# A change to a kernel

A Trainium2 kernel in Tile for eight cores. Each change is traced through the code before it is run; then its result is given, and at the end why.

## The inputs

From the reference program:

~~~python
D_MODEL = 1024
BATCH = 1
SEQ = 512
DEPTH = 1
EPS = 1e-6
NEG_BIG = -1e30
LB_FLOOR = 1e-20
A_HEADS = 4
A_HEAD_DIM = 64
A_KV_LATENT = 128
IDX_HEADS = 4
IDX_DIM = 64
MAX_TOPK = 256
Q_BLOCK = 128
N_BUCKETS = 32
MAX_DISTANCE = 128
B_HEADS = 4
B_DK = 64
B_DV = 64
B_GATE_RANK = 16
B_GATE_TAU = 16.0
C_WIDTH = 256
C_BLOCKS = 4
C_CONV = 4
C_EXP = 8.0
D_HEADS = 4
D_DK = 64
D_DV = 64
CHUNK = 64
N_BRANCH = 4
D_FF = 4 * D_MODEL
IN_SPLITS = (
    A_HEADS * A_HEAD_DIM, A_KV_LATENT, IDX_HEADS * IDX_DIM, IDX_DIM, IDX_HEADS,
    B_HEADS * B_DK, B_HEADS * B_DK, B_HEADS * B_DV, B_GATE_RANK, B_HEADS * B_DV,
    C_WIDTH, C_WIDTH,
    D_HEADS * D_DK, D_HEADS * D_DK, D_HEADS * D_DV, D_HEADS * D_DV,
)
IN_COLS = sum(IN_SPLITS)
kernel_name = 'hybrid_dsa_gla_rglru_hgrn2_block'
_first_inputs = setup_float32
~~~

## The kernel

This version passes the check below.

~~~python
import math
from contextlib import ExitStack
import ml_dtypes
import numpy as np
import concourse.bass as bass
from concourse import mybir
ACT = mybir.ActivationFunctionType
ALU = mybir.AluOpType
AX = mybir.AxisListType.X
BF = mybir.dt.bfloat16
F32 = mybir.dt.float32
RG = [list(range(8))]
EIGHT = ("core_a", "core_b", "hbm")
NEG = -1e30
EPS = 1e-6
SMALL = [16, 4, 1, 8, 2]
SLOTS = [(256, 0, 0), (128, 0, 1), (64, 1, 0), (32, 1, 1), (16, 2, 0), (8, 2, 1), (4, 3, 0), (2, 3, 1), (1, 4, 0)]
def input_shard_spec():
    return {
        "norm2_g": (None, EIGHT),
        "w_br_a": (None, None, EIGHT),
        "w_br_b": (None, None, EIGHT),
        "w_br_c": (None, None, EIGHT),
        "w_br_d": (None, None, EIGHT),
        "w_out": (None, None, EIGHT),
        "w_ff1": (None, None, EIGHT),
        "w_ff2": (None, EIGHT, None),
    }
def _bucket_onehot():
    n = np.maximum(np.arange(8)[:, None] * 64 + 63 - np.arange(576)[None, :], 0)
    nf = np.maximum(n, 16).astype(np.float32)
    large = 16 + (np.log(nf / np.float32(16)) / np.float32(math.log(8.0)) * np.float32(16)).astype(np.int32)
    b = np.where(n < 16, n, np.minimum(large, 31))
    return (np.arange(32)[None, :, None] == b[:, None, :]).astype(ml_dtypes.bfloat16)
def _tables():
    q = np.arange(8)[:, None, None] * 64 + (63 - np.arange(128) % 64)[None, :, None]
    s = np.arange(512)[None, None, :]
    full = np.where(s <= q, s * -1e-20, NEG).astype(np.float32)
    top = np.concatenate([full[:, :64, :256], full[:, 64:, 256:]], axis=1)
    sel = np.zeros((8, 128, 8), np.float32)
    for c in range(8):
        b = float(c < 4)
        d = 1.0 - b
        sel[c] = [b, d, NEG if b else math.log(1e-20), 1 / 16 if b else 1.0, 0.125 * b + 0.5 * d, 0.5 * d, 0, 0]
    t = np.arange(128)[None, :]
    u = np.arange(128)[:, None]
    mats = [(u > t), (u <= t), np.ones((128, 128), bool)]
    for m in (64, 32, 16, 8, 4, 2, 1):
        same = (u // (2 * m)) == (t // (2 * m))
        ref = (t // (2 * m)) * 2 * m + m - 1
        mats.append(same & (((t <= ref) & (u > t) & (u <= ref)) | ((t > ref) & (u > ref) & (u <= t))))
    mats = np.stack(mats, axis=1).astype(ml_dtypes.bfloat16)
    j = np.arange(128)[:, None] % 32
    i = np.arange(32)[None, :]
    masks = [(j // (2 * m) == i // (2 * m)) & (j % (2 * m) < m) & (i % (2 * m) >= m) for m in SMALL]
    masks.append(j == i)
    masks = np.stack(masks, axis=1).astype(ml_dtypes.bfloat16)
    eye = np.eye(128, dtype=np.float32)
    stack = np.concatenate([np.eye(64), np.eye(64)], axis=0)
    stack = np.concatenate([stack, stack], axis=1).astype(np.float32)
    swap = np.roll(eye, 64, axis=1)
    k = np.arange(128)
    fold = (k[:, None] % 32 == k[None, :] % 32).astype(np.float32)
    consts = np.concatenate([stack, swap, fold], axis=1)
    half = [(k[:, None] // 64 == g) & (k[:, None] % 64 == k[None, :] % 64) for g in range(2)]
    rows = [(k[None, :] // 32 == c) & (k[:64, None] == 32 * h + k[None, :] % 32) for h in range(2) for c in range(4)]
    rows = np.concatenate(rows, axis=1).astype(ml_dtypes.bfloat16)
    eyes = np.concatenate([eye, 2 * eye] + half, axis=1).astype(ml_dtypes.bfloat16)
    cb = np.concatenate([mats.reshape(128, -1), masks.reshape(128, -1)], axis=1)
    return top, sel, cb, consts, eyes, rows
def kernel(tc, ins, outs):
    nc = tc.nc
    pid = nc.partition_id()
    with tc.sbuf_pool(name="sb", bufs=1) as sb, ExitStack() as st:
        _build(tc, nc, pid, ins, outs, sb, st)
def _build(tc, nc, pid, ins, outs, sb, st):
    pools = [sb]
    def T(shape, dt, name, main=False):
        return (sb if main else pools[-1]).tile(shape, dt, name=name)
    def push(name):
        stk = ExitStack()
        pools.append(stk.enter_context(tc.sbuf_pool(name=name, bufs=1, reuse_waits="tile")))
        return stk
    banks = ExitStack()
    psum = {n: banks.enter_context(tc.psum_pool(name="ps" + n, bufs=b)) for n, b in (("a", 3), ("g", 3), ("c", 1), ("h", 1))}
    def PS(shape=(128, 512), dt=F32, pool="a"):
        return psum[pool].tile(list(shape), dt, name="ps" + pool)
    def after(*ins_):
        stk = ExitStack()
        for i in ins_:
            stk.enter_context(tc.issue_after(i.ins))
        return stk
    V, S, G, TE = nc.vector, nc.scalar, nc.gpsimd, nc.tensor
    top_np, sel_np, cb_np, consts_np, eyes_np, rows_np = _tables()
    top_d = nc.inline_tensor(top_np, name="c_top")
    sel_d = nc.inline_tensor(sel_np, name="c_sel")
    cb_d = nc.inline_tensor(cb_np, name="c_cb")
    consts_d = nc.inline_tensor(consts_np, name="c_consts")
    rows_d = nc.inline_tensor(rows_np, name="c_rows")
    eyes_d = nc.inline_tensor(eyes_np, name="c_eyes")
    hot_d = nc.inline_tensor(_bucket_onehot(), name="c_hot")
    isd = pid // 4
    par = pid % 2
    tq = pid // 2
    h4 = pid % 4
    x = ins["x"][0]
    w_in = ins["w_in"][0]
    LN = "natural_log_exp_and_others"
    S.preload_act_table_set(LN)
    YC = T([128, 4, 2, 128], BF, "YC", True)
    YF = T([128, 8, 512], BF, "YF", True)
    YL = YF[0:64]
    YA = T([128, 2, 8, 64], BF, "YA", True)
    M = T([128, 8, 512], BF, "M", True)
    XG = T([128, 8, 512], BF, "XG", True)
    X1 = T([64, 8, 128], BF, "X1", True)
    quad = lambda t, h: t[:, 4 * h : 4 * h + 4, :].rearrange("p a (b f) -> p (a b) f", b=2)
    REC = [quad(M, 0), quad(M, 1)]
    FIN = [quad(YF, 0), quad(YF, 1)]
    early = push("early")
    pre = push("pre")
    xt = T([128, 4, 1024], BF, "xt")
    xs = T([128, 4, 1024], BF, "xs")
    for t in range(4):
        nc.sync.dma_start(out=xt[:, t, :], in_=x[128 * t : 128 * t + 128, :])
    pools.append(pools[1])
    eyes = T([128, 512], BF, "eyes", True)
    eye = eyes[:, 0:128]
    nc.gpsimd.dma_start(out=eyes[:], in_=eyes_d[:])
    rows = T([32, 128], BF, "rows")
    V.memset(rows[:], 0.0)
    n1 = T([8, 128], BF, "n1")
    nc.gpsimd.dma_start(out=n1[:], in_=ins["norm1_g"][0].rearrange("(k p) -> k p", p=128))
    sel = T([128, 8], F32, "sel", True)
    nc.gpsimd.dma_start(out=sel[:], in_=sel_d[bass.ds(pid, 1)].rearrange("a p f -> (a p) f"))
    hot = T([32, 576], BF, "hot")
    nc.gpsimd.dma_start(out=hot[:], in_=hot_d[bass.ds(pid, 1)].rearrange("a p f -> (a p) f"))
    relb = T([32, 4], BF, "relb")
    nc.gpsimd.dma_start(out=relb[:], in_=ins["rel_bias"][:, :])
    wgk2 = T([16, 64], BF, "wgk2")
    bgk = T([1, 64], BF, "bgk")
    nc.gpsimd.dma_start(out=wgk2[:], in_=ins["w_gk2"][0][:, bass.ds(h4 * 64, 64)])
    nc.gpsimd.dma_start(out=bgk[:], in_=ins["b_gk"][:, bass.ds(h4 * 64, 64)])
    nc.gpsimd.dma_start(out=rows[14:18, :], in_=ins["conv_w"][0][:, bass.ds(par * 128, 128)])
    for i, nm in enumerate(("conv_b", "b_rg_a", "b_rg_x", "lru_lambda")):
        nc.gpsimd.dma_start(out=rows[18 + i : 19 + i, :], in_=ins[nm][:, bass.ds(par * 128, 128)])
    nc.gpsimd.dma_start(out=rows[8:9, :], in_=ins["kv_norm_g"][:, :])
    nc.gpsimd.dma_start(out=rows[9:10, :], in_=ins["norm2_g"][:, :])
    nc.gpsimd.dma_start(out=rows[10:14, :], in_=ins["b_gate"][0].rearrange("(n d) -> n d", n=4)[:, bass.ds(pid * 128, 128)])
    def win(name, off, n):
        t = T([128, 8, n], BF, name)
        nc.sync.dma_start(out=t[:], in_=w_in[:, off if isinstance(off, slice) else bass.ds(off, n)].rearrange("(k p) d -> p k d", p=128))
        return t
    wAi = win("wAi", slice(384, 708), 324)
    consts = T([128, 384], F32, "consts", True)
    nc.sync.dma_start(out=consts[:], in_=consts_d[:])
    wlr = win("wlr", slice(1476, 1492), 16)
    wz = T([128, 8, 5, 64], BF, "wz")
    for slot, off in ((0, pid * 64 + 964 + isd * 1296), (2, pid * 64 + 708 + isd * 1296), (3, pid * 64 + 1492 + isd * 1280), (4, pid * 64 + 1220 + isd * 1296)):
        nc.sync.dma_start(out=wz[:, :, slot, :], in_=w_in[:, bass.ds(off, 64)].rearrange("(k p) d -> p k d", p=128))
    topm = T([128, 256], F32, "topm")
    nc.sync.dma_start(out=topm[:], in_=top_d[bass.ds(pid, 1)].rearrange("a p f -> (a p) f"))
    wck = win("wck", slice(256, 384), 128)
    cb = T([128, 10 * 128 + 6 * 32], BF, "cb")
    nc.sync.dma_start(out=cb[:], in_=cb_d[:])
    cmat = cb[:, 0:1280].rearrange("p (n t) -> p n t", n=10)
    masks = cb[:, 1280:1472].rearrange("p (n t) -> p n t", n=6)
    wcx = win("wcx", par * 128 + 1748, 128)
    wrg = {}
    for nm in ("w_rg_a", "w_rg_x"):
        t = T([128, 128], BF, nm)
        G.memset(t[:], 0.0)
        for i in range(2):
            nc.gpsimd.dma_start(
                out=t[64 * i : 64 * i + 64, 64 * i : 64 * i + 64],
                in_=ins[nm][0][bass.ds(par * 2 + i, 1)].rearrange("a i j -> (a i) j"),
            )
        wrg[nm] = t
    wAq = win("wAq", slice(0, 256), 256)
    wuk = T([64, 4, 128], BF, "wuk")
    nc.sync.dma_start(out=wuk[:], in_=ins["w_uk"][0].rearrange("h d c -> d h c"))
    wcy = win("wcy", par * 128 + 2004, 128)
    wg = T([128, 8, 4, 128], BF, "wg", True)
    for n in (1, 3, 0, 2):
        nc.sync.dma_start(
            out=wg[:, :, n, :], in_=ins["w_gate"][0][:, bass.ds(pid * 128 + n * 1024, 128)].rearrange("(k p) d -> p k d", p=128)
        )
    gpair = T([128, 2, 64], BF, "gpair")
    nc.sync.dma_start(out=gpair[:, 0, :], in_=ins["gla_norm_g"][0].partition_broadcast(128))
    nc.sync.dma_start(out=gpair[:, 1, :], in_=ins["hgrn_norm_g"][0].partition_broadcast(128))
    wuv = T([128, 4, 64], BF, "wuv")
    nc.sync.dma_start(out=wuv[:], in_=ins["w_uv"][0].rearrange("h c d -> c h d"))
    wba = T([128, 2, 128], BF, "wba", True)
    wbc = T([128, 2, 128], BF, "wbc", True)
    wbb = T([64, 4, 128], BF, "wbb", True)
    wbd = T([64, 4, 128], BF, "wbd", True)
    nc.sync.dma_start(out=wbc[:], in_=ins["w_br_c"][0].rearrange("(k p) d -> p k d", p=128))
    nc.sync.dma_start(out=wbb[:], in_=ins["w_br_b"][0].rearrange("(k p) d -> p k d", p=64))
    nc.sync.dma_start(out=wbd[:], in_=ins["w_br_d"][0].rearrange("(k p) d -> p k d", p=64))
    nc.sync.dma_start(out=wba[:], in_=ins["w_br_a"][0].rearrange("(k p) d -> p k d", p=128))
    wout = T([128, 8, 128], BF, "wout", True)
    nc.sync.dma_start(out=wout[:], in_=ins["w_out"][0].rearrange("(k p) d -> p k d", p=128))
    wf1 = T([128, 8, 512], BF, "wf1", True)
    nc.sync.dma_start(out=wf1[:], in_=ins["w_ff1"][0].rearrange("(k p) d -> p k d", p=128))
    wf2 = T([128, 4, 1024], BF, "wf2", True)
    nc.sync.dma_start(out=wf2[:], in_=ins["w_ff2"][0].rearrange("(k p) d -> p k d", p=128))
    gfin = T([128, 256], BF, "gfin", True)
    for c in range(4):
        nc.sync.dma_start(
            out=gfin[32 * c : 32 * c + 32, :], in_=ins["final_norm_g"][256 * c : 256 * c + 256].partition_broadcast(32)
        )
    rsel = T([64, 8, 128], BF, "rsel", True)
    nc.sync.dma_start(out=rsel[:].rearrange("p n m -> p (n m)"), in_=rows_d[:])
    epsb = T([128, 1], F32, "epsb", True)
    V.memset(epsb[:], EPS)
    halfs = T([128, 1], F32, "halfs", True)
    V.memset(halfs[:], -0.5)
    tinyb = T([128, 1], F32, "tinyb", True)
    V.memset(tinyb[:], 1e-18)
    ring = st.enter_context(
        tc.collective(
            replica_groups=RG,
            shared_outs=[YC[:], YF[:], YA[:], M[:], XG[:], X1[:]],
            sems=12,
        )
    )
    def send(cc, i, dst, src, **kw):
        inc = cc.remote_dma_broadcast_einops(dst, src, remote_sem=cc.sems[i], **kw)
        cc.wait_inc(cc.sems[i], inc, acquire=[dst])
    def rsqrt(out, ss, n, parts=128):
        S.activation(out, ss, ACT.Ln, bias=epsb[:parts, :], scale=1.0 / n)
        return S.activation(out, out, ACT.Exp, scale=-0.5)
    hand = ExitStack()
    hand.enter_context(tc.manual_schedule(engines={mybir.EngineType.PE}))
    zero = T([128, 512], BF, "zero", True)
    V.memset(zero[:], 0.0)
    def dum(n, w=512):
        for i in range(n):
            TE.matmul(idle[:, 0:w], zero[:, 0:128], zero[:, 0:w], start=True, stop=True)
    idle = PS(pool="h")
    dum(8)
    def mm8(out, lf, rf, n=8, last=True):
        for k in range(n):
            TE.matmul(out, lf(k), rf(k), start=(k == 0), stop=(last and k == n - 1))
    hk = lambda k: hT[:, k, :]
    ss = T([128, 4], F32, "ss")
    rs = T([128, 4], F32, "rs")
    junk = T([128, 1024], BF, "junk", True)
    junk2 = T([128, 1024], BF, "junk2")
    vec = T([128, 32], F32, "vec", True)
    vech = T([128, 32], F32, "vech", True)
    pts = [[PS([128, 4, 256], BF, "ag"[i]) for i in range(2)] for _ in range(2)]
    hT = T([128, 8, 512], BF, "hT")
    vn = T([128, 8], F32, "vn")
    def square(t):
        if t % 2:
            V.scalar_tensor_tensor(junk2[:], xt[:, t, :], 1.0, xt[:, t, :], ALU.mult, ALU.mult, accum_out=ss[:, t : t + 1])
        else:
            S.activation(junk[:], xt[:, t, :], ACT.Square, accum_out=ss[:, t : t + 1])
    def scaled(t):
        rsqrt(rs[:, t : t + 1], ss[:, t : t + 1], 1024)
        V.tensor_scalar(xs[:, t, :], xt[:, t, :], rs[:, t : t + 1], None, ALU.mult)
        trans(t)
    def trans(t):
        for k in range(8):
            TE.transpose(pts[t // 2][k // 4][:, k % 4, 128 * (t % 2) : 128 * (t % 2) + 128], xs[:, t, 128 * k : 128 * k + 128], eye)
    def evac(half):
        o = slice(256 * half, 256 * half + 256)
        for k in (0, 4, 1, 5, 2, 6, 3, 7):
            src = pts[half][k // 4][:, k % 4, :]
            if k >= 4:
                V.tensor_scalar(hT[:, k, o], src, vn[:, k : k + 1], None, ALU.mult)
            else:
                S.activation(hT[:, k, o], src, ACT.Copy, scale=vn[:, k : k + 1])
    with tc.manual_schedule(engines={mybir.EngineType.Activation, mybir.EngineType.DVE}):
        square(0)
        square(1)
        scaled(0)
        scaled(1)
        dum(2)
        square(2)
        square(3)
        scaled(2)
        pv = PS([128, 8], BF, "c")
        TE.transpose(pv[:], n1[:], eyes[:8, :8])
        rsqrt(rs[:, 3:4], ss[:, 3:4], 1024)
        V.tensor_scalar(xs[:, 3, :], xt[:, 3, :], rs[:, 3:4], None, ALU.mult)
        V.tensor_copy(vn[:], pv[:])
        evac(0)
        trans(3)
        dum(4)
        evac(1)
    hTo = T([128, 8, 64], BF, "hTo")
    l_hTo = V.tensor_copy(hTo[:, :, ::-1], hT[:, :, bass.ds(pid * 64, 64)])
    xown = T([128, 4, 128], BF, "xown", True)
    with after(l_hTo):
        V.tensor_copy(xown[:], xt[:, :, bass.ds(pid * 128, 128)])
    pre.close()
    mid = push("mid")
    p_ik = PS([64, 512])
    ko = (0, 4, 1, 5, 2, 6, 3, 7)
    mm8(p_ik[:], lambda k: wAi[:, ko[k], 256:320], lambda k: hT[:, ko[k], :])
    ikT = T([64, 512], BF, "ikT")
    S.activation(ikT[:], p_ik[:], ACT.Copy)
    p_iq = PS([64, 4, 64])
    for h in range(4):
        mm8(p_iq[:, h, :], lambda k: wAi[:, k, 64 * h : 64 + 64 * h], lambda k: hTo[:, k, :])
    iqT = T([64, 4, 64], BF, "iqT")
    V.tensor_copy(iqT[:], p_iq[:])
    p_iw = PS([128, 4])
    for g in range(2):
        mm8(p_iw[64 * g : 64 * g + 64, :], lambda k: hTo[:, k, :], lambda k: wAi[:, k, 320:324])
    iws = T([128, 2], F32, "iws")
    for g in range(2):
        V.tensor_scalar(iws[64 * g : 64 * g + 64, :], p_iw[64 * g : 64 * g + 64, g::2], 1.0 / 16, None, ALU.mult)
    wzf = lambda a: wz[:, :, a, :]
    p_wt = PS([16, 8, 128], BF, "g")
    for k in range(8):
        TE.transpose(p_wt[:, k, :], wlr[:, k, :], eye)
    wlrT = T([16, 8, 128], BF, "wlrT")
    S.activation(wlrT[:], p_wt[:], ACT.Copy)
    selw = T([128, 2, 128], F32, "selw")
    rel = T([128, 2, 512], F32, "rel")
    for p in range(2):
        V.tensor_scalar(selw[:, p, :], consts[:, 0:128], iws[:, p : p + 1], None, ALU.mult)
        ps = PS()
        TE.matmul(ps[:], iqT[:, 2 * p : 2 * p + 2, :].rearrange("d h r -> d (h r)"), ikT[:], start=True, stop=True)
        if p == 0:
            V.tensor_scalar(rel[:, p, :], ps[:], 0.0, None, ALU.max)
        else:
            S.activation(rel[:, p, :], ps[:], ACT.Relu)
    p_kv = PS([128, 4, 128])
    def kv(t):
        mm8(p_kv[:, t, :], lambda k: hT[:, k, 128 * t : 128 * t + 128], lambda k: wck[:, k, :])
    kv(0)
    p_wz = PS([128, 8, 64], F32, "g")
    for k in range(8):
        TE.matmul(p_wz[:, k, :], wlrT[:, k, :], wgk2[:], start=True, stop=True)
    p_top = PS([128, 256])
    for g in range(2):
        for p in range(2):
            TE.matmul(
                p_top[64 * g : 64 * g + 64, :], selw[:, p, 0:64], rel[:, p, 256 * g : 256 * g + 256], start=(p == 0), stop=(p == 1)
            )
    wk0 = T([128, 256], F32, "wk0")
    wk1 = T([128, 256], F32, "wk1")
    V.tensor_tensor(wk0[:], p_top[:], topm[:], ALU.add)
    ones = T([1, 128], BF, "ones")
    G.memset(ones[:], 1.0)
    G.tensor_scalar(bgk[:], bgk[:], sel[0:1, 0:1], None, ALU.mult)
    with after(l_hTo):
        V.tensor_scalar(wzf(1), wzf(0), sel[:, 1:2], None, ALU.mult)
    V.scalar_tensor_tensor(wzf(1), p_wz[:], sel[:, 0:1], wzf(1), ALU.mult, ALU.add)
    with after(l_hTo):
        V.tensor_scalar(wzf(0), wzf(0), sel[:, 0:1], None, ALU.mult)
    p_kz = PS([128, 4, 2, 64], F32, "g")
    for t in range(4):
        ts_ = slice(128 * t, 128 * t + 128)
        mm8(p_kz[:, t].rearrange("p a d -> p (a d)"), lambda k: hT[:, k, ts_], lambda k: wz[:, k, 0:2, :].rearrange("p a d -> p (a d)"), last=False)
        TE.matmul(p_kz[:, t, 1, :], ones[:], bgk[:], start=False, stop=True)
    bv = T([4, 576], BF, "bv")
    for i in range(2):
        pb = PS([4, 288], F32, "ch"[i])
        TE.matmul(pb[:], relb[:], hot[:, 288 * i : 288 * i + 288], start=True, stop=True)
        S.activation(bv[:, 288 * i : 288 * i + 288], pb[:], ACT.Copy)
    bvd = nc.dram_tensor("bvd", [4, 576], BF)
    nc.gpsimd.dma_start(out=bvd[:], in_=bv[:])
    btile = T([128, 2, 512], BF, "btile")
    for p in range(2):
        src = bvd[2 * p, 0:512]
        src = bass.AP(src.tensor, src.offset, [[576, 2], [1, 64], [1, 512]])
        nc.gpsimd.dma_start(out=btile[:, p, :], in_=src)
    pv = PS([128, 32], BF, "c")
    TE.transpose(pv[:], rows[:], eyes[:32, :32])
    V.tensor_copy(vec[:], pv[:])
    G.tensor_scalar(vech[:], vec[:], 0.5, None, ALU.mult)
    sp = T([128, 4], F32, "sp")
    lam = vec[:, 21:22]
    V.scalar_tensor_tensor(sp[:, 0:1], lam, -1.0, lam, ALU.mult, ALU.min)
    S.activation(sp[:, 0:1], sp[:, 0:1], ACT.Exp)
    l_sp = S.activation(sp[:, 0:1], sp[:, 0:1], ACT.Ln, bias=1.0)
    G.tensor_scalar(sp[:, 1:2], lam, -1.0, 0.0, ALU.mult, ALU.max)
    G.tensor_tensor(sp[:, 0:1], sp[:, 0:1], sp[:, 1:2], ALU.add)
    G.tensor_scalar(sp[:, 1:2], sp[:, 0:1], 4.0, None, ALU.mult)
    G.tensor_scalar(sp[:, 2:3], sp[:, 0:1], -4.0, None, ALU.mult)
    G.tensor_scalar(sp[:, 3:4], sp[:, 0:1], -8.0, None, ALU.mult)
    dg = T([128, 4, 128], BF, "dg")
    for j in range(4):
        V.tensor_scalar(dg[:, j, :], eye, vec[:, 14 + j : 15 + j], None, ALU.mult)
    kvs = T([128, 1], F32, "kvs")
    G.tensor_scalar(kvs[:], vec[:, 8:9], 0.125, None, ALU.mult)
    for t in range(1, 4):
        kv(t)
    kss = T([128, 4], F32, "kss")
    krs = T([128, 4], F32, "krs")
    ckn = T([128, 4, 128], BF, "ckn")
    for t in range(4):
        S.activation(junk[:, 0:128], p_kv[:, t, :], ACT.Square, accum_out=kss[:, t : t + 1])
    l_kv = rsqrt(krs[:], kss[:], 128)
    for t in range(4):
        S.activation(ckn[:, t, :], p_kv[:, t, :], ACT.Copy, scale=krs[:, t : t + 1])
    p_qr = PS([128, 4, 2, 64], F32, "g")
    p_v = PS([128, 4, 64], F32, "g")
    def qrv(t):
        ts_ = slice(128 * t, 128 * t + 128)
        mm8(p_qr[:, t].rearrange("p a d -> p (a d)"), lambda k: hT[:, k, ts_], lambda k: wz[:, k, 2:4, :].rearrange("p a d -> p (a d)"))
        mm8(p_v[:, t], lambda k: hT[:, k, ts_], lambda k: wz[:, k, 4, :])
    for t in range(4):
        qrv(t)
    kz = T([128, 4, 2, 64], F32, "kz")
    S.activation(kz[:], p_kz[:], ACT.Copy)
    zz = kz[:, :, 1, :]
    t4 = lambda name, dt=F32: T([128, 4, 64], dt, name)
    az = t4("az")
    S.activation(az[:], zz, ACT.Abs)
    S.activation(az[:], az[:], ACT.Exp, scale=-1.0)
    S.activation(az[:], az[:], ACT.Ln, bias=1.0)
    Ls = t4("Ls")
    V.scalar_tensor_tensor(Ls[:], zz, 0.0, az[:], ALU.min, ALU.subtract)
    fd = t4("fd")
    lhi = t4("lhi", BF)
    V.tensor_scalar(fd[:], Ls[:], sel[:, 2:3], None, ALU.subtract)
    V.scalar_tensor_tensor(fd[:], fd[:], -1.0, fd[:], ALU.mult, ALU.min)
    S.activation(fd[:], fd[:], ACT.Exp)
    l_fd = S.activation(fd[:], fd[:], ACT.Ln, bias=1.0)
    V.scalar_tensor_tensor(lhi[:], Ls[:], sel[:, 2:3], fd[:], ALU.max, ALU.add)
    kd = t4("kd")
    V.tensor_tensor(kd[:], Ls[:], zz, ALU.subtract)
    l_kd = S.activation(kd[:], kd[:], ACT.Exp)
    kk = T([128, 4, 2, 64], BF, "kk")
    V.scalar_tensor_tensor(kk[:, :, 0, :], kd[:], sel[:, 1:2], kz[:, :, 0, :], ALU.mult, ALU.add)
    V.tensor_copy(kk[:, :, 1, :], kk[:, :, 0, :])
    qr = T([128, 4, 2, 64], F32, "qr")
    S.activation(qr[:], p_qr[:], ACT.Copy)
    vv = t4("vv", BF)
    S.activation(vv[:], p_v[:], ACT.Copy)
    with after(l_sp, l_kv, l_fd, l_kd):
        pre2 = S.preload_act_table_set("exp_and_others")
    tanhs = []
    def tanh(out, in_, **kw):
        with after(pre2):
            i = S.activation(out, in_, ACT.Tanh, **kw)
        tanhs.append(i)
        return i
    EE = T([128, 5, 512], BF, "EE")
    kE = T([128, 5, 512], BF, "kE")
    qE = T([128, 5, 512], BF, "qE")
    tqr = T([128, 4, 2, 64], F32, "tqr")
    tanh(tqr[:], qr[:], scale=0.5)
    qm = t4("qm")
    V.tensor_scalar(qm[:], tqr[:, :, 0, :], sel[:, 5:6], sel[:, 4:5], ALU.mult, ALU.add)
    qq = T([128, 4, 2, 64], BF, "qq")
    V.tensor_tensor(qq[:, :, 0, :], qm[:], qr[:, :, 0, :], ALU.mult)
    V.tensor_copy(qq[:, :, 1, :], qq[:, :, 0, :])
    srt = T([128, 128], F32, "srt")
    wk2 = T([128, 256], F32, "wk2")
    cur, nxt, spare = wk0, wk1, wk2
    for i in range(16):
        V.max(srt[:, 8 * i : 8 * i + 8], cur[:])
        if i < 15:
            V.match_replace(nxt[:], srt[:, 8 * i : 8 * i + 8], cur[:], -3e38)
            cur, nxt, spare = nxt, spare, nxt
    def decay(slot):
        ps = PS(pool="g")
        np_ = 0
        for m, sl, cp in SLOTS:
            if sl != slot:
                continue
            np_ = max(np_, 64 * cp + 64)
            for t in range(4):
                if m == 256:
                    ops = [(t, 0 if t < 2 else 1)]
                    if t in (0, 3):
                        ops.append((1 if t == 0 else 2, 2))
                elif m == 128:
                    ops = [(t, t % 2)]
                else:
                    ops = [(t, 3 + (64, 32, 16, 8, 4, 2, 1).index(m))]
                for n, (s_, c_) in enumerate(ops):
                    TE.matmul(
                        ps[64 * cp : 64 * cp + 64, 128 * t : 128 * t + 128], lhi[:, s_, :], cmat[:, c_, :], start=(n == 0), stop=(n == len(ops) - 1)
                    )
        P_ = slice(0, np_)
        S.activation(EE[P_, slot, :], ps[P_, :], ACT.Exp, scale=sel[P_, 3:4])
    gate = T([128, 4, 512], F32, "gate", True)
    gps = {}
    gseq = [(n, k) for n in (0, 1, 3, 2) for k in range(8)]
    def gate_tanh(n):
        tanh(gate[:, n, :], gps[n][:], scale=0.5, bias=vech[:, 10 + n : 11 + n])
    def fill(count):
        for _ in range(count):
            n, k = gseq.pop(0)
            if k == 0:
                gps[n] = PS(pool={0: "h", 1: "c", 3: "g", 2: "a"}[n])
            TE.matmul(gps[n][:], wg[:, k, n, :], hT[:, k, :], start=(k == 0), stop=(k == 7))
            if k == 7:
                gate_tanh(n)
    decay(2)
    decay(3)
    decay(4)
    p_cx = PS(pool="c")
    mm8(p_cx[:], lambda k: wcx[:, k, :], hk)
    xp = T([128, 515], BF, "xp")
    G.memset(xp[:, 0:3], 0.0)
    S.activation(xp[:, 3:515], p_cx[:], ACT.Copy)
    p_ct = PS([128, 512], BF)
    for t in range(4):
        TE.transpose(p_ct[:, 128 * t : 128 * t + 128], ckn[:, t, :], eye)
    ckT = T([128, 512], BF, "ckT")
    S.activation(ckT[:], p_ct[:], ACT.Copy)
    kT = T([128, 512], BF, "kT")
    qT = T([128, 512], BF, "qT")
    for i, (src, dst) in enumerate(((kk, kT), (qq, qT))):
        fill(3 * i)
        ps = PS([128, 512], BF, "g")
        for t in range(4):
            TE.transpose(ps[:, 128 * t : 128 * t + 128], src[:, t].rearrange("p a d -> p (a d)"), eye)
        S.activation(dst[:], ps[:], ACT.Copy)
    decay(0)
    p_aq = PS([64, 4, 64])
    for h in range(4):
        mm8(p_aq[:, h, :], lambda k: wAq[:, k, 64 * h : 64 * h + 64], lambda k: hTo[:, k, :])
    aqT = T([64, 4, 64], BF, "aqT")
    S.activation(aqT[:], p_aq[:], ACT.Copy)
    decay(1)
    p_xc = PS(pool="c")
    for j in range(4):
        TE.matmul(p_xc[:], dg[:, j, :], xp[:, j : j + 512], start=(j == 0), stop=(j == 3))
    xc = T([128, 512], BF, "xc")
    S.activation(xc[:], p_xc[:], ACT.Identity, bias=vec[:, 18:19])
    p_ql = PS([128, 256])
    for h in range(4):
        TE.matmul(p_ql[:, 64 * h : 64 * h + 64], wuk[:, h, :], aqT[:, h, :], start=True, stop=True)
    ql = T([128, 256], BF, "ql")
    S.activation(ql[:], p_ql[:], ACT.Copy, scale=kvs[:])
    for slot in (2, 3, 4, 0, 1):
        P_ = slice(0, 64 if slot == 4 else 128)
        (G if slot in (0, 1, 4) else V).tensor_tensor(kE[P_, slot, :], EE[P_, slot, :], kT[P_, :], ALU.mult)
        V.tensor_tensor(qE[P_, slot, :], EE[P_, slot, :], qT[P_, :], ALU.mult)
    at = T([128, 4, 128], BF, "at")
    G.memset(at[:], 0.0)
    mm = T([128, 6, 4, 32], BF, "mm")
    p_d = []
    def diag(half):
        pd = PS([128, 3, 4, 32], pool="g")
        p_d.append(pd)
        cp = half
        for l3 in range(3):
            l = 3 * half + l3
            for c in range(4):
                for b in range(4):
                    o = slice(128 * c + 32 * b, 128 * c + 32 * b + 32)
                    if l < 5:
                        sl = 2 + l3
                        kl, ql_ = kE[64 * cp : 64 * cp + 64, sl, o], qE[64 * cp : 64 * cp + 64, sl, o]
                    else:
                        kl, ql_ = kT[64:128, o], qT[64:128, o]
                    TE.matmul(pd[32 * b : 32 * b + 32, l3, c, :], kl, ql_, start=True, stop=True, tile_position=(64 * cp, 32 * b))
        V.tensor_tensor(mm[:, 3 * half : 3 * half + 3], pd[:], masks[:, 3 * half : 3 * half + 3, :].unsqueeze(2).to_broadcast([128, 3, 4, 32]), ALU.mult)
    fill(1)
    with tc.high_priority():
        p_sw = PS([128, 128])
        TE.matmul(p_sw[:], consts[:, 128:256], srt[:], start=True, stop=True)
        mrg = T([128, 128], F32, "mrg")
        V.scalar_tensor_tensor(mrg[:], srt[:], NEG / 10, p_sw[:, ::-1], ALU.max, ALU.max)
        thr = T([128, 1], F32, "thr")
        V.tensor_reduce(thr[:], mrg[:], AX, ALU.min)
        pen = T([128, 256], BF, "pen")
        l_pen = V.tensor_scalar(pen[:], wk0[:], thr[:], NEG, ALU.is_lt, ALU.mult)
    tr = T([128, 512], F32, "tr")
    ti = T([128, 512], F32, "ti")
    th = T([128, 512], F32, "th")
    p_ra = PS(pool="c")
    TE.matmul(p_ra[:], wrg["w_rg_a"][:], xc[:], start=True, stop=True)
    tanh(tr[:], p_ra[:], scale=0.5, bias=vech[:, 19:20])
    tanh(th[:], tr[:], scale=sp[:, 1:2], bias=sp[:, 1:2])
    aa = T([128, 512], F32, "aa")
    a2 = T([128, 512], F32, "a2")
    S.activation(a2[:], tr[:], ACT.Exp, scale=sp[:, 3:4], bias=sp[:, 3:4])
    p_lg = []
    for p in range(2):
        ps = PS()
        TE.matmul(ps[:], ql[:, 128 * p : 128 * p + 128], ckT[:], start=True, stop=False)
        TE.matmul(ps[:], eye, btile[:, p, :], start=False, stop=False)
        p_lg.append(ps)
    fill(0)
    with tc.high_priority():
        mx = T([128, 2], F32, "mx")
        sm = T([128, 2], F32, "sm")
        pr = T([128, 2, 512], BF, "pr")
        prT = T([128, 4, 2, 128], BF, "prT")
        for p in range(2):
            for g in range(2):
                TE.matmul(p_lg[p][:, 256 * g : 256 * g + 256], eyes[:, 256 + 128 * g : 384 + 128 * g], pen[:], start=False, stop=(g == 1))
            V.tensor_reduce(mx[:, p : p + 1], p_lg[p][:], AX, ALU.max, negate=True)
            l_pr = S.activation(pr[:, p, :], p_lg[p][:], ACT.Exp, bias=mx[:, p : p + 1], accum_out=sm[:, p : p + 1])
            V.reciprocal(sm[:, p : p + 1], sm[:, p : p + 1])
            l_sc = V.tensor_scalar(pr[:, p, :], pr[:, p, :], sm[:, p : p + 1], None, ALU.mult)
    p_rx = PS(pool="g")
    TE.matmul(p_rx[:], wrg["w_rg_x"][:], xc[:], start=True, stop=True)
    with after(l_pr):
        tanh(ti[:], p_rx[:], scale=0.5, bias=vech[:, 20:21])
    diag(0)
    p_cy = PS([128, 128], F32, "c")
    mm8(p_cy[:], lambda k: wcy[:, k, :], lambda k: hT[:, k, bass.ds(tq * 128, 128)])
    cy = T([128, 128], F32, "cy")
    cy2 = T([128, 128], F32, "cy2")
    with after(l_pr):
        S.activation(cy[:], p_cy[:], ACT.Copy)
        S.activation(cy2[:], p_cy[:], ACT.Square)
    diag(1)
    fill(1)
    prT_of = []
    def probs_t(p):
        with tc.high_priority():
            for t in range(4):
                TE.transpose(p_pt[:, t, p, :], pr[:, p, 128 * t : 128 * t + 128], eye)
            prT_of.append(V.tensor_copy(prT[:, :, p, :], p_pt[:, :, p, :]))
    p_pt = PS([128, 4, 2, 128], BF)
    probs_t(0)
    p256 = PS([128, 2, 256], pool="g")
    for j in range(2):
        TE.matmul(p256[:, j, :], kE[0:64, 0, 128 * j : 128 * j + 128], qE[0:64, 0, 256:512], start=True, stop=True)
    a256 = T([128, 2, 256], BF, "a256")
    pmx = PS([128, 512], pool="g")
    for j in range(2):
        TE.matmul(
            pmx[:, 128 * j : 128 * j + 128],
            kE[64:128, 0, 256 * j : 256 * j + 128],
            qE[64:128, 0, 256 * j + 128 : 256 * j + 256],
            start=True,
            stop=True,
        )
    p32 = pmx[:, 256:384].rearrange("p (c i) -> p c i", c=4)
    for c in range(4):
        for b in range(2):
            o = 128 * c + 64 * b
            TE.matmul(p32[64 * b : 64 * b + 64, c, :], kE[64:128, 1, o : o + 64], qE[64:128, 1, o + 32 : o + 64], start=True, stop=True)
    probs_t(1)
    l_prT = prT_of[1]
    p64 = PS([64, 4, 64], pool="g")
    for c in range(4):
        TE.matmul(p64[:, c, :], kE[0:64, 1, 128 * c : 128 * c + 64], qE[0:64, 1, 128 * c + 64 : 128 * c + 128], start=True, stop=True)
    G.tensor_tensor(mm[:, 0:3], mm[:, 0:3], mm[:, 3:6], ALU.add)
    G.tensor_tensor(mm[:, 0], mm[:, 0], mm[:, 1], ALU.add)
    for b in range(4):
        P_ = slice(32 * b, 32 * b + 32)
        l_at = (V if b > 1 else G).tensor_tensor(at[P_, :, 32 * b : 32 * b + 32], mm[P_, 0], mm[P_, 2], ALU.add)
        l_at0 = l_at if b < 2 else l_at0
    with after(l_pr):
        S.activation(a256[:].rearrange("p a i -> p (a i)"), p256[:].rearrange("p a i -> p (a i)"), ACT.Copy)
        a128 = T([128, 2, 128], BF, "a128")
        S.activation(a128[:].rearrange("p a i -> p (a i)"), pmx[:, 0:256], ACT.Copy)
        for b in range(2):
            S.activation(at[64 * b : 64 * b + 32, :, 64 * b + 32 : 64 * b + 64], p32[64 * b : 64 * b + 32], ACT.Copy)
        S.activation(at[0:64, :, 64:128], p64[:], ACT.Copy)
    with after(l_at0):
        G.tensor_scalar(cy2[:], cy2[:], 0.044715, 1.0, ALU.mult, ALU.add)
    G.tensor_tensor(cy2[:], cy2[:], cy[:], ALU.mult)
    sr = t4("sr")
    G.tensor_scalar(sr[:], tqr[:, :, 1, :], 1.0, None, ALU.add)
    G.tensor_tensor(sr[:], sr[:], qr[:, :, 1, :], ALU.mult)
    gsel = T([128, 2, 64], F32, "gsel")
    G.tensor_scalar(gsel[:, 0, :], gpair[:, 0, :], sel[:, 0:1], 0.5, ALU.mult, ALU.mult)
    G.tensor_scalar(gsel[:, 1, :], gpair[:, 1, :], sel[:, 1:2], 0.5, ALU.mult, ALU.mult)
    G.tensor_tensor(gsel[:, 0, :], gsel[:, 0, :], gsel[:, 1, :], ALU.add)
    G.tensor_tensor(sr[:], sr[:], gsel[:, 0:1, :].to_broadcast([128, 4, 64]), ALU.mult)
    with after(l_pr, *tanhs):
        pre3 = S.preload_act_table_set(LN)
    with after(l_prT):
        V.scalar_tensor_tensor(th[:], a2[:], 1.0, th[:], ALU.add, ALU.mult)
    with tc.high_priority():
        p_ol = PS([128, 256])
        for p in range(2):
            fill(p)
            for t in range(4):
                TE.matmul(p_ol[:, 128 * p : 128 * p + 128], ckn[:, t, :], prT[:, t, p, :], start=(t == 0), stop=(t == 3))
        olT = T([128, 4, 64], BF, "olT")
        l_ol = V.tensor_scalar(olT[:].rearrange("p h r -> p (h r)"), p_ol[:], vec[:, 8:9], None, ALU.mult)
    p_o = PS([128, 4, 64], pool="g")
    for c in range(4):
        ops = [(at[:, c, :], vv[:, c, :])]
        if c % 2:
            ops.append((a128[:, c // 2, :], vv[:, c - 1, :]))
        if c >= 2:
            for j in range(2):
                ops.append((a256[:, j, 128 * (c - 2) : 128 * (c - 2) + 128], vv[:, j, :]))
        for n, (l, r) in enumerate(ops):
            TE.matmul(p_o[:, c, :], l, r, start=(n == 0), stop=(n == len(ops) - 1))
    with tc.high_priority():
        osq = t4("osq")
        with after(pre3):
            l_osq = S.activation(osq[:], p_o[:], ACT.Square)
        oss = T([128, 4], F32, "oss")
        V.tensor_reduce(oss[:], osq[:], AX, ALU.add)
        og = t4("og")
        V.tensor_tensor(og[:], p_o[:], sr[:], ALU.mult)
    fill(1)
    with tc.high_priority():
        p_ya = PS([128, 2, 64])
        for h in range(4):
            g = h % 2
            TE.matmul(p_ya[64 * g : 64 * g + 64, h // 2, :], wuv[:, h, :], olT[:, h, :], start=True, stop=True)
        ya = T([128, 2, 64], BF, "ya", True)
        l_ya = V.tensor_copy(ya[:, :, ::-1], p_ya[:])
    with after(l_osq):
        l_th = S.activation(th[:], th[:], ACT.Ln, bias=tinyb[:])
    with after(l_th):
        S.activation(oss[:], oss[:], ACT.Ln, bias=epsb[:], scale=1.0 / 64)
        l_rs = S.activation(oss[:], oss[:], ACT.Exp, scale=-0.5)
    with after(l_rs):
        l_th = S.activation(th[:], th[:], ACT.Exp, scale=0.5)
    with after(l_th):
        l_ln = [S.activation(aa[:], tr[:], ACT.Exp, scale=sp[:, 2:3], bias=sp[:, 2:3])]
    with after(l_ya):
        V.scalar_tensor_tensor(ti[:], ti[:], 1.0, xc[:], ALU.add, ALU.mult)
    with after(l_pr, *l_ln):
        pre2 = S.preload_act_table_set("exp_and_others")
    tanh(cy2[:], cy2[:], scale=math.sqrt(2 / math.pi))
    with tc.high_priority():
        yt = t4("yt", BF)
        V.tensor_tensor(yt[:], og[:], oss[:].unsqueeze(2).to_broadcast([128, 4, 64]), ALU.mult)
    fill(8)
    p_yt = PS([64, 512], BF, "g")
    for c in range(4):
        TE.transpose(p_yt[:, 128 * c : 128 * c + 128], yt[:, c, :], eye)
    yl = T([64, 512], BF, "yl", True)
    V.tensor_copy(yl[:], p_yt[:])
    with after(l_pen):
        V.scalar_tensor_tensor(cy[:], cy2[:], 1.0, cy[:], ALU.add, ALU.mult)
    for h in range(2):
        o = slice(256 * h, 256 * h + 256)
        with after(l_ya if h else l_prT):
            V.tensor_tensor(th[:, o], th[:, o], ti[:, o], ALU.mult)
            V.tensor_tensor_scan(a2[:, o], aa[:, o], th[:, o], a2[:, 255:256] if h else 0.0, ALU.mult, ALU.add)
    yc = T([128, 128], BF, "yc", True)
    V.scalar_tensor_tensor(yc[:], a2[:, bass.ds(tq * 128, 128)], 0.25, cy[:], ALU.mult, ALU.mult)
    fill(len(gseq) - 8)
    send(ring, 2, YA[:], ya[:], repeat="R p a r -> S p a R r")
    send(ring, 1, YL, yl[:], repeat="R p t -> S p R t")
    send(ring, 0, YC[:].rearrange("p a b t -> p (a b) t"), yc[:], repeat="R p t -> S p R t")
    def branch(n, prods):
        ps = PS(pool={0: "a", 1: "a", 3: "g", 2: "g"}[n])
        for i, (l, r) in enumerate(prods):
            TE.matmul(ps[:], l, r, start=(i == 0), stop=(i == len(prods) - 1))
        return ps
    p_br = {
        0: branch(0, [(wba[:, b, :], YA[:, b, :, :].rearrange("p c r -> p (c r)")) for b in range(2)]),
        1: branch(1, [(wbb[:, h, :], YL[:, h, :]) for h in range(4)]),
        3: branch(3, [(wbd[:, h, :], YL[:, 4 + h, :]) for h in range(4)]),
    }
    fill(len(gseq))
    with after(*tanhs):
        S.preload_act_table_set(LN)
    p_br[2] = branch(2, [(wbc[:, b, :], YC[:, :, b, :]) for b in range(2)])
    idle = PS(pool="h")
    dum(12)
    hand.close()
    mid.close()
    early.close()
    push_late = push("late")
    banks.close()
    psum["a"] = banks.enter_context(tc.psum_pool(name="psl", bufs=8))
    mg = T([128, 4, 512], F32, "mg")
    def gated(n, ps, cs):
        V.scalar_tensor_tensor(mg[:, n, cs], gate[:, n, cs], 1.0, ps[:, cs], ALU.add, ALU.mult)
    mgb = T([128, 512], BF, "mgb")
    HS = [slice(0, 256), slice(256, 512)]
    for h in range(2):
        for n in (0, 1, 3, 2):
            gated(n, p_br[n], HS[h])
            if n:
                dst = mgb if n == 2 else mg[:, 0, :]
                V.tensor_tensor(dst[:, HS[h]], mg[:, 0, HS[h]], mg[:, n, HS[h]], ALU.add)
        send(ring, 3 + h, M[:, :, HS[h]], mgb[:, HS[h]], repeat="R p t -> S p R t")
    perm = lambda v: v.rearrange("p (t r a) -> p r t a", t=2, r=8)
    xg = T([128, 512], BF, "xg")
    x1 = T([128, 512], BF, "x1")
    x1t = T([128, 4, 128], BF, "x1t")
    uT = T([128, 4, 512], BF, "uT")
    Pp = [T([128, 8, 256], BF, f"P{h}") for h in range(2)]
    x1c = [T([128, 256], F32, f"x1c{h}") for h in range(2)]
    x2 = [T([128, 256], F32, f"x2{h}") for h in range(2)]
    fo = [T([128, 256], BF, f"fo{h}") for h in range(2)]
    s1 = T([128, 2, 4], F32, "s1")
    for h in range(2):
        p_x1 = PS([128, 256])
        for k in range(8):
            TE.matmul(p_x1[:], wout[:, k, :], M[:, k, HS[h]], start=(k == 0), stop=False)
        for t in range(2):
            TE.matmul(p_x1[:, 128 * t : 128 * t + 128], xown[:, 2 * h + t, :], eyes[:, 128:256], start=False, stop=(t == 1))
        V.tensor_scalar(perm(xg[:, HS[h]]), p_x1[:].rearrange("p (r t a) -> p r t a", r=8, t=2), vec[:, 9:10], 0.5, ALU.mult, ALU.mult)
        send(ring, 5 + h, XG[:, :, HS[h]], xg[:, HS[h]], repeat="R p t -> S p R t")
        S.activation(perm(x1[:, HS[h]]), p_x1[:].rearrange("p (r t a) -> p r t a", r=8, t=2), ACT.Copy, scale=0.5)
    p_x1t = PS([128, 4, 128], BF)
    for t in range(4):
        TE.transpose(p_x1t[:, t, :], x1[:, 128 * t : 128 * t + 128], eye)
    S.activation(x1t[:], p_x1t[:], ACT.Copy)
    send(ring, 7, X1[:], x1t[:], rearrange="R (S a) t f -> S (t a) R f")
    def ff1(h):
        for f2 in range(2):
            ps = PS([128, 2, 256])
            for i in range(2):
                f = 2 * f2 + i
                mm8(ps[:, i, :], lambda k: wf1[:, k, 128 * f : 128 * f + 128], lambda k: XG[:, k, HS[h]])
            r_ = T([128, 2, 256], BF, f"relu{h}{f2}")
            S.activation(r_[:], ps[:], ACT.Relu)
            V.tensor_tensor(uT[:, 2 * f2 : 2 * f2 + 2, HS[h]], r_[:], r_[:], ALU.mult)
    def ff2(h):
        for t in range(2):
            for c in range(2):
                ps = PS()
                for f in range(4):
                    o = 256 * h + 128 * t
                    TE.matmul(ps[:], uT[:, f, o : o + 128], wf2[:, f, 512 * c : 512 * c + 512], start=(f == 0), stop=(f == 3))
                dst = Pp[h][:].rearrange("p (c t) f -> p t c f", t=2)[:, t, 2 * c : 2 * c + 2, :]
                src = ps[:].rearrange("p (c f) -> p c f", c=2)
                if c:
                    S.activation(dst, src, ACT.Copy)
                else:
                    V.tensor_copy(dst, src)
        send(ring, 8 + h, REC[h], Pp[h][:], rearrange="R (S a) t f -> S (t a) R f")
    def resid(h):
        ps = PS([128, 256])
        for c in range(4):
            TE.matmul(ps[:], rsel[:, 4 * h + c, :], X1[:, 2 * c : 2 * c + 2, :].rearrange("p r f -> p (r f)"), start=(c == 0), stop=(c == 3))
        S.activation(x1c[h][:], ps[:], ACT.Copy)
        S.activation(junk[:, 0:256], x1c[h][:], ACT.Square, accum_out=s1[:, h, 0:1])
    def resid_norm(h):
        pf = PS([128, 1])
        TE.matmul(pf[:], consts[:, 256:384], s1[:, h, 0:1], start=True, stop=True)
        V.tensor_scalar(s1[:, h, 1:2], pf[:], 1.0 / 1024, EPS, ALU.mult, ALU.add)
        V.reciprocal(s1[:, h, 1:2], s1[:, h, 1:2])
    ov = outs[0][0].rearrange("(h r t) (c f) -> h c t r f", h=2, r=8, c=4)
    def final(h):
        ps = PS([128, 256])
        for r in range(8):
            TE.matmul(ps[:], eye, REC[h][:, r, :], start=(r == 0), stop=(r == 7))
        V.scalar_tensor_tensor(x2[h][:], ps[:], s1[:, h, 1:2], x1c[h][:], ALU.mult, ALU.add)
        S.activation(junk[:, 0:256], x2[h][:], ACT.Square, accum_out=s1[:, h, 2:3])
        pf = PS([128, 1])
        TE.matmul(pf[:], consts[:, 256:384], s1[:, h, 2:3], start=True, stop=True)
        S.activation(s1[:, h, 3:4], pf[:], ACT.Ln, bias=epsb[:], scale=1.0 / 1024)
        S.activation(s1[:, h, 3:4], s1[:, h, 3:4], ACT.Exp, scale=-0.5)
        V.scalar_tensor_tensor(fo[h][:], x2[h][:], s1[:, h, 3:4], gfin[:], ALU.mult, ALU.mult)
        send(ring, 10 + h, FIN[h], fo[h][:], repeat="R p f -> S p R f")
        for c in range(4):
            nc.sync.dma_start(out=ov[h, c], in_=FIN[h][32 * c : 32 * c + 32, :, :])
    ff1(0)
    resid(0)
    resid(1)
    ff2(0)
    ff1(1)
    resid_norm(0)
    resid_norm(1)
    ff2(1)
    final(0)
    final(1)
    st.close()
    push_late.close()
    banks.close()
~~~

## The check

Each version is built for the chip and then run in the instruction-level simulator with its race detector on. The run must end, and the outputs must be finite and agree with the reference within bounds. A version can fail by a data race, a semaphore race, a deadlock, NaN or inf, wrong values, a read of memory that it has not written, or a refusal by the build. The simulator fills memory that was never written with NaN and refuses most reads of bytes that still belong to an earlier tile. Tile gives a tile its slot at its first write; tiles of one tag take their slots in the order in which the code first writes them, while other ready work may be reordered; a deadlock over slots is found when the kernel is built.

## Change 1, to the kernel above

~~~diff
--- before.py
+++ after.py
@@ -209,8 +209,6 @@
         nc.sync.dma_start(
             out=gfin[32 * c : 32 * c + 32, :], in_=ins["final_norm_g"][256 * c : 256 * c + 256].partition_broadcast(32)
         )
-    rsel = T([64, 8, 128], BF, "rsel", True)
-    nc.sync.dma_start(out=rsel[:].rearrange("p n m -> p (n m)"), in_=rows_d[:])
     epsb = T([128, 1], F32, "epsb", True)
     V.memset(epsb[:], EPS)
     halfs = T([128, 1], F32, "halfs", True)
@@ -221,7 +219,7 @@
         tc.collective(
             replica_groups=RG,
             shared_outs=[YC[:], YF[:], YA[:], M[:], XG[:], X1[:]],
-            sems=12,
+            sems=13,
         )
     )
     def send(cc, i, dst, src, **kw):
@@ -766,23 +764,26 @@
         V.scalar_tensor_tensor(mg[:, n, cs], gate[:, n, cs], 1.0, ps[:, cs], ALU.add, ALU.mult)
     mgb = T([128, 512], BF, "mgb")
     HS = [slice(0, 256), slice(256, 512)]
-    for h in range(2):
-        for n in (0, 1, 3, 2):
+    for n in (0, 1, 3, 2):
+        for h in range(2):
             gated(n, p_br[n], HS[h])
             if n:
                 dst = mgb if n == 2 else mg[:, 0, :]
                 V.tensor_tensor(dst[:, HS[h]], mg[:, 0, HS[h]], mg[:, n, HS[h]], ALU.add)
-        send(ring, 3 + h, M[:, :, HS[h]], mgb[:, HS[h]], repeat="R p t -> S p R t")
+            if n == 2:
+                send(ring, 3 + h, M[:, :, HS[h]], mgb[:, HS[h]], repeat="R p t -> S p R t")
     perm = lambda v: v.rearrange("p (t r a) -> p r t a", t=2, r=8)
     xg = T([128, 512], BF, "xg")
     x1 = T([128, 512], BF, "x1")
     x1t = T([128, 4, 128], BF, "x1t")
     uT = T([128, 4, 512], BF, "uT")
     Pp = [T([128, 8, 256], BF, f"P{h}") for h in range(2)]
-    x1c = [T([128, 256], F32, f"x1c{h}") for h in range(2)]
-    x2 = [T([128, 256], F32, f"x2{h}") for h in range(2)]
+    x1c = [T([128, 256], BF, f"x1c{h}") for h in range(2)]
+    x2 = T([128, 256], F32, "x2")
+    res = T([128, 3, 256], F32, "res")
+    resb = T([128, 2, 256], BF, "resb")
     fo = [T([128, 256], BF, f"fo{h}") for h in range(2)]
-    s1 = T([128, 2, 4], F32, "s1")
+    s1 = T([128, 2, 8], F32, "s1")
     for h in range(2):
         p_x1 = PS([128, 256])
         for k in range(8):
@@ -809,43 +810,69 @@
     def ff2(h):
         for t in range(2):
             for c in range(2):
-                ps = PS()
-                for f in range(4):
-                    o = 256 * h + 128 * t
-                    TE.matmul(ps[:], uT[:, f, o : o + 128], wf2[:, f, 512 * c : 512 * c + 512], start=(f == 0), stop=(f == 3))
-                dst = Pp[h][:].rearrange("p (c t) f -> p t c f", t=2)[:, t, 2 * c : 2 * c + 2, :]
-                src = ps[:].rearrange("p (c f) -> p c f", c=2)
-                if c:
-                    S.activation(dst, src, ACT.Copy)
-                else:
-                    V.tensor_copy(dst, src)
+                o = 256 * h + 128 * t
+                last = h and t and c
+                for q in range(2 if last else 1):
+                    n = 256 if last else 512
+                    ps = PS([128, n])
+                    for f in range(4):
+                        w = 512 * c + 256 * q
+                        TE.matmul(ps[:], uT[:, f, o : o + 128], wf2[:, f, w : w + n], start=(f == 0), stop=(f == 3))
+                    d = 2 * c + q
+                    dst = Pp[h][:].rearrange("p (c t) f -> p t c f", t=2)[:, t, d : d + n // 256, :]
+                    src = ps[:].rearrange("p (c f) -> p c f", f=256)
+                    if c and not q:
+                        S.activation(dst, src, ACT.Copy)
+                    else:
+                        V.tensor_copy(dst, src)
         send(ring, 8 + h, REC[h], Pp[h][:], rearrange="R (S a) t f -> S (t a) R f")
     def resid(h):
-        ps = PS([128, 256])
         for c in range(4):
-            TE.matmul(ps[:], rsel[:, 4 * h + c, :], X1[:, 2 * c : 2 * c + 2, :].rearrange("p r f -> p (r f)"), start=(c == 0), stop=(c == 3))
-        S.activation(x1c[h][:], ps[:], ACT.Copy)
+            nc.sync.dma_start(
+                out=x1c[h][32 * c : 32 * c + 32, :], in_=X1[32 * h : 32 * h + 32, 2 * c : 2 * c + 2, :].rearrange("p r f -> p (r f)")
+            )
         S.activation(junk[:, 0:256], x1c[h][:], ACT.Square, accum_out=s1[:, h, 0:1])
     def resid_norm(h):
         pf = PS([128, 1])
         TE.matmul(pf[:], consts[:, 256:384], s1[:, h, 0:1], start=True, stop=True)
         V.tensor_scalar(s1[:, h, 1:2], pf[:], 1.0 / 1024, EPS, ALU.mult, ALU.add)
-        V.reciprocal(s1[:, h, 1:2], s1[:, h, 1:2])
+        V.reciprocal(s1[:, h, 2:3], s1[:, h, 1:2])
     ov = outs[0][0].rearrange("(h r t) (c f) -> h c t r f", h=2, r=8, c=4)
-    def final(h):
+    def rstd(h):
+        pf = PS([128, 1])
+        TE.matmul(pf[:], consts[:, 256:384], s1[:, h, 3:4], start=True, stop=True)
+        S.activation(s1[:, h, 4:5], pf[:], ACT.Ln, bias=epsb[:], scale=1.0 / 1024)
+        S.activation(s1[:, h, 4:5], s1[:, h, 4:5], ACT.Exp, scale=-0.5)
+    def store(h, c):
+        nc.sync.dma_start(out=ov[h, c], in_=FIN[h][32 * c : 32 * c + 32, :, :])
+    def final0():
+        V.tensor_reduce(x2[:], REC[0].rearrange("p r f -> p f r"), AX, ALU.add)
+        V.scalar_tensor_tensor(x2[:], x2[:], s1[:, 0, 2:3], x1c[0][:], ALU.mult, ALU.add)
+        S.activation(junk[:, 0:256], x2[:], ACT.Square, accum_out=s1[:, 0, 3:4])
+        rstd(0)
+        V.scalar_tensor_tensor(fo[0][:], x2[:], s1[:, 0, 4:5], gfin[:], ALU.mult, ALU.mult)
+        send(ring, 10, FIN[0], fo[0][:], repeat="R p f -> S p R f")
+        for c in range(4):
+            store(0, c)
+    def prep1():
+        V.tensor_scalar(res[:, 0, :], x1c[1][:], s1[:, 1, 1:2], None, ALU.mult)
+        V.tensor_copy(resb[:, 0, :], res[:, 0, :])
+        V.tensor_tensor(resb[:, 1, :], res[:, 0, :], resb[:, 0, :], ALU.subtract)
+        V.tensor_scalar(res[:, 2, :], gfin[:], s1[:, 1, 2:3], None, ALU.mult)
+    def final1():
         ps = PS([128, 256])
+        for i in range(2):
+            TE.matmul(ps[:], eye, resb[:, i, :], start=(i == 0), stop=False)
         for r in range(8):
-            TE.matmul(ps[:], eye, REC[h][:, r, :], start=(r == 0), stop=(r == 7))
-        V.scalar_tensor_tensor(x2[h][:], ps[:], s1[:, h, 1:2], x1c[h][:], ALU.mult, ALU.add)
-        S.activation(junk[:, 0:256], x2[h][:], ACT.Square, accum_out=s1[:, h, 2:3])
-        pf = PS([128, 1])
-        TE.matmul(pf[:], consts[:, 256:384], s1[:, h, 2:3], start=True, stop=True)
-        S.activation(s1[:, h, 3:4], pf[:], ACT.Ln, bias=epsb[:], scale=1.0 / 1024)
-        S.activation(s1[:, h, 3:4], s1[:, h, 3:4], ACT.Exp, scale=-0.5)
-        V.scalar_tensor_tensor(fo[h][:], x2[h][:], s1[:, h, 3:4], gfin[:], ALU.mult, ALU.mult)
-        send(ring, 10 + h, FIN[h], fo[h][:], repeat="R p f -> S p R f")
-        for c in range(4):
-            nc.sync.dma_start(out=ov[h, c], in_=FIN[h][32 * c : 32 * c + 32, :, :])
+            TE.matmul(ps[:], eye, REC[1][:, r, :], start=False, stop=(r == 7))
+        S.activation(junk[:, 0:256], ps[:], ACT.Square, scale=s1[:, 1, 2:3], accum_out=s1[:, 1, 3:4])
+        rstd(1)
+        V.scalar_tensor_tensor(fo[1][:], ps[:], s1[:, 1, 4:5], res[:, 2, :], ALU.mult, ALU.mult)
+        for i in range(2):
+            P_ = slice(64 * i, 64 * i + 64)
+            send(ring, 11 + i, FIN[1][P_], fo[1][P_, :], repeat="R p f -> S p R f")
+            store(1, 2 * i)
+            store(1, 2 * i + 1)
     ff1(0)
     resid(0)
     resid(1)
@@ -853,9 +880,10 @@
     ff1(1)
     resid_norm(0)
     resid_norm(1)
+    prep1()
     ff2(1)
-    final(0)
-    final(1)
+    final0()
+    final1()
     st.close()
     push_late.close()
     banks.close()
~~~

### Trace

1. The diff, hunk by hunk.
   - `rsel` (64×8×128 BF, 2048 bytes per partition, main pool) and its load from `rows_d` go.
   - `sems=12` becomes `sems=13`.
   - The merge loop swaps: `n` outer, `h` inner; sends 3 and 4 move under `if n == 2`.
   - `x1c` becomes BF; `x2` becomes one tile; `res`, `resb` are new; `s1` grows to 8 columns per half.
   - `ff2` splits its last group into two 256-column PSUM tiles.
   - `resid` becomes four SBUF-to-SBUF DMAs per half; `resid_norm` writes its reciprocal to column 2.
   - `final` becomes `rstd`, `store`, `final0`, `prep1`, `final1`; the last send is split over semaphores 11 and 12.
   - The call list gains `prep1()` before `ff2(1)`.

2. Removed names. `rsel` was read only in the old `resid`, which is rewritten. `rows_d` remains an inline tensor without a reader, harmless data. `x2[h]` no longer occurs: every use is `x2[:]`, in `final0` only. No dangling name is left.

3. Merge loop. Is a sum taken before its term exists? Trips: (0,h0), (0,h1) write `mg[:, 0]` only. (1,h0) writes `mg[:, 1, 0:256]` and adds into `mg[:, 0, 0:256]`; n=3 does the same. The last pair, (2,h0) and (2,h1), writes `mgb[:, HS[h]]`. Each half still sees 0, 1, 3, 2. `send(ring, 3 + h, ...)` follows its own half's add, and the next write to `mgb` is in the other 256 columns, so send 3 and that write touch disjoint bytes. The `p_br` tiles are each read by two `gated` calls as before. Closed.

4. `resid`: are the rows and columns right? `x1t` is sent with "R (S a) t f -> S (t a) R f", with a=16 and t=4, so X1 partition is 16t+a and R is the 128-wide feature block. Half h is partitions 32h to 32h+31. For c=0 the DMA takes R 0..1 into `x1c` rows 0..31; c=1 takes R 2..3 into rows 32..63; c=3 takes R 6..7 into rows 96..127. The old `rsel` picked `k[:64] == 32*h + m % 32` at `m // 32 == c`: the same map. For h=1 the last row is 63, inside X1's 64. The partition is dim 0 on both sides and the merged (r f) is 256 contiguous elements. Both sides are BF, so an SP-issued DMA makes no cast, which the Trainium skill's DMA page reserves for GpSimd. Values are the same BF numbers the identity-like matmul gave.

5. Who orders these DMAs after the remote writes? `send(ring, 7, X1[:], ...)` ends in `cc.wait_inc(..., acquire=[dst])`, before `resid` in program order, so X1 is acquired before a reader. The final output stores already read acquired FIN bytes through the same kind of queue. The Square reads all 128 rows of `x1c`, written by four tracked DMAs. `x1c` has no earlier writer. Closed.

6. Does removing PE's read of X1 expose M? REC[0] is `M[:, 0:4, :]`, all 512 columns, and overlaps the columns that peers' second `p_x1` reads. A peer sending REC[0] early would overwrite them. Formerly PE passed through `resid` before `ff2(0)`. Now the link runs through ScalarE: Square of `x1c` comes before the `ff2(0)` copies in code order. That is code order only, since Tile may reorder ready work. The stronger guard is in the collective: its sends target bytes declared in `shared_outs`, and the documented ready signals are ones its peers wait for. A send into REC[0] therefore awaits the receiver's readiness, after its tracked M reads. No hand-made order is needed; the implementation of that handshake is not printed, so a small doubt stays.

7. `ff2` by hand. h=0, t=0, c=0: `last`=0, one trip, n=512, w=0, d=0, dst blocks 0:2. c=1: w=512, d=2, blocks 2:4. At h=t=c=1: `last`=1, two trips; q=0 takes w=512, d=2, block 2:3 by ScalarE; q=1 takes w=768, d=3, block 3:4 by VectorE. `src` is "p (c f)" with f=256, giving c=2 or c=1, matching dst. Every tile gets four matmuls with start at f=0 and stop at f=3. Each 1024-byte tile is padded to a bank, so the ScalarE and VectorE reads of the two halves are in different banks while live. All eight Pp[1] blocks are written.

8. PSUM slots. After `banks.close()` there are 8 slots of one tag. Order: two `p_x1`, `p_x1t`, two for ff1(0), four for ff2(0), two for ff1(1), two `pf`, five for ff2(1), `pf`, `ps`, `pf`. Is there a tile held while needing a later slot? `final1`'s `ps` is held with one `pf`; every other has its evacuation before the next dependency. The `pf` of `resid_norm` needs X1, sent earlier. No cycle.

9. `final0`. REC[0] is [128, 8, 256]; "p r f -> p f r" puts r innermost with step 256, and `tensor_reduce` over X gives 256 F32 values. The accumulation output is F32, so no low-precision sum. Then x2 = sum·`s1[2]` + x1c: `s1[:, 0, 2:3]` is written by `resid_norm(0)`, `V.reciprocal(s1[:, h, 2:3], s1[:, h, 1:2])`. Square fills column 3, `rstd` folds it into column 4, and the `fo[0]` line reads 4. All written before read.

10. `final1` algebra. `res[:,0]` = x1c·(ms+eps), from column 1, now left unreciprocated. `resb` holds its BF head and BF remainder, with the subtraction formed from F32 before rounding. PSUM gets head + remainder + ΣREC = x2/s with s = column 2. Square uses `scale=s1[:, 1, 2:3]`, so column 3 is Σx2². `res[:, 2]` = gfin·s, and fo = ps·rstd·gfin·s = x2·rstd·gfin. Correct. Start is set only at i=0 and stop at r=7, ten matmuls into one bank. `prep1` writes `res` and `resb` before; `res[:, 1]` is never written and never read. Each VectorE instruction has at most one PSUM tensor, and its SBUF operands start at partition 0.

11. ScalarE Square and VectorE's final product read the same bank. Can they coincide, which the Trainium skill's PSUM page counts as a collision? The product needs column 4, produced from column 3 by Square through `rstd`. Ordered.

12. Split send. Indices used: 0, 1, 2, 3, 4, 5, 6, 7, 8, 9, 10, 11, 12, thirteen values with `sems=13`, each used once. Send 11 covers FIN rows 0..63, stores c=0,1 read rows 0..31 and 32..63; send 12 covers rows 64..127, stores c=2,3 read 64..127. Does store(1,0) collide with send 12's arrivals? Disjoint partitions. Sources `fo[1][0:64]` and `[64:128]` are whole from one instruction. The 64-partition form exists already in `yl`; a start at 64 keeps partitions in dim 0. FIN[1] overlays half of the old YL bytes, whose branch matmuls end before any M send, hence long before.

13. Space. `rsel` frees 2048 bytes; x1c and x2 fall from 4096 to 2048, `res` adds 3072, `resb` 1024, `s1` 32. The net growth is about 32 bytes; the late pool follows the release of the early one. Small.

14. Weighing. No wrong index, unwritten read or illegal operand was found. The riskiest new access is the sync DMA reading X1 in `resid`, with PE's indirect ordering gone; `cc.wait_inc(cc.sems[i], inc, acquire=[dst])` closes the read, and readiness signalling covers the overwrite of M. The remaining doubt is the half-partition send and that unseen handshake. The forecast is a pass.

Verdict before the run: it passes the check (chance of passing: 83 in 100).

### Result

The version failed with a data race.

~~~text
concourse.bass_interp.WorkerRaceCondition: Worker process crashed during simulation: 1 (exit code 1), 2 (exit code 1), 3 (exit code 1), 4 (exit code 1), 5 (exit code 1), 6 (exit code 1), 7 (exit code 1), 8 (exit code 1)
Worker 1 raised bass_rust.RaceCondition: Multi-core race on M_120: prior op issued by core 0, current op issued by core 1 (detected on core 0)
WRITE(M_120) without proper synchronization with prior op READ(M_120) which is core 0 PE instruction #1175, but this WRITE is only synchronized with core 0 PE instructions through #1173.
Prior Instruction I-1251 :  PE Matmult wait:S[DMAHOSTGEN1_88]>=32 out=[dt.float32@psa_1250_set:[[256, 128], [1, 256]]] in=[dt.bfloat16@M_120_set+256:[[4096, 128], [1, 256]], dt.bfloat16@wout_210_set:[[1024, 128], [1, 128]]] start_tensor_calc=True stop_tensor_calc=False tile_size=(128, 128) tile_position=(0, 0) ldweights=False  layer=timed_kernel
Current Instruction I-1347 :  PL RemoteDMABroadcastHostgenTriggerAnt wait:S[Activation_88]>=88 out=[dt.bfloat16@M_120_set:[[4096, 128], [1, 2048]]] in=[dt.bfloat16@P0_1225_set:[[2048, 128], [1, 2048]]] contiguous_bytes=512 remote_sem=109 remote_sem_name=collective_8_88 local_sem_update=SyncUpdate(sync_type='semaphore', id=135, ant_name='DMAHOSTGEN1_88', update_mode='sem-add-imm', update_value=16, update_reg=None) src_stride_d=4194304 src_stride_i=262144 src_stride_j=512 dst_stride_s=512 dst_stride_i=262144 dst_stride_j=4194304 dim_i=16 dim_j=8 dst_shared=False cce=0 cce_dtype=0 replica_group_s [cut]
Prior Instruction Traceback:
File "kernel.py", line 75, in kernel
_build(tc, nc, pid, ins, outs, sb, st)
File "kernel.py", line 790, in _build
TE.matmul(p_x1[:], wout[:, k, :], M[:, k, HS[h]], start=(k == 0), stop=False)
~~~

## Why change 1 failed

Another version passed the same check. Against the failing version:

~~~diff
--- before.py
+++ after.py
@@ -115,8 +115,8 @@
     XG = T([128, 8, 512], BF, "XG", True)
     X1 = T([64, 8, 128], BF, "X1", True)
     quad = lambda t, h: t[:, 4 * h : 4 * h + 4, :].rearrange("p a (b f) -> p (a b) f", b=2)
-    REC = [quad(M, 0), quad(M, 1)]
-    FIN = [quad(YF, 0), quad(YF, 1)]
+    REC = [quad(YF, 0), quad(M, 1)]
+    FIN = [quad(M, 0), quad(YF, 1)]
     early = push("early")
     pre = push("pre")
     xt = T([128, 4, 1024], BF, "xt")
~~~

The message names core 0's second-half `p_x1` matmul (`M_120_set+256`) as the reader and core 1's send on `collective_8` as the writer of `REC[0]`, that is `M[:, 0:4, :]`.

That matmul waits for send 4. Core 1's send 8 takes its data from `ff1(0)` and `ff2(0)`, fed by send 5, which follows the first-half `p_x1` alone. Hence "only synchronized ... through #1173".

Before the change the code gave PE `resid`, reading `X1`, ahead of `ff2(0)`. `X1` comes from send 7, after every core's second-half `p_x1`. The edit moved that read to DMAs and a ScalarE Square, which Tile likely placed after the `ff2(0)` copies.

Rule: a send with `rearrange=` or `repeat=` is a push, which adds to its receivers' semaphore and by itself waits for no peer's reads of what an earlier send of the same `ring` brought; an order can come through data the sender itself waited for.

`REC = [quad(YF, 0), quad(M, 1)]` is a cure. The `YL` reads in YF precede each core's send 3, which feeds send 5. `FIN[0]` in M is safe because `final0` reads `x1c[0]`, hence all of send 7. `REC[1]` follows send 6.

On a chip this was not run: the order is missing, but the print shows no overwritten read.

The trace in hindsight. Step 6 found the right buffer, the right reader and the lost PE link, then closed the suspicion with "A send into REC[0] therefore awaits the receiver's readiness, after its tracked M reads". No printed line makes send 8 wait for a peer's second-half `p_x1` reads of M; `cc.wait_inc(..., acquire=[dst])` orders only this core's own accesses. The message shows the send waiting on `S[Activation_88]>=88`.

The same step admitted that the ScalarE link was code order only, and should have stopped there. Walking back from send 8 shows it: `Pp[0]`, `uT`, `XG[:, :, HS[0]]`, send 5, `p_x1` for h=0. Nothing in that chain touches h=1. Step 14 repeated the false closure as "readiness signalling covers the overwrite of M". The counts in steps 7, 8, 12 and 13 hold.

To carry over. When a change moves a read of remotely received data off an engine whose queue leads to a later push, trace that push back through its data alone and check that it still follows every peer's last read of the destination bytes.
